# Attention phase: value-times-weight matmuls grouped over up to three key blocks, value differences formed in the value tile's own buffer, pool sizes rebalanced

A Trainium2 kernel in Tile, reviewed for correctness before it was run.

## The reference

~~~python
import math
import jax, jax.numpy as jnp
from jax import lax
import numpy as np
D_MODEL = 1024
BATCH = 1
SEQ = 2048
DEPTH = 1
N_META = 16
N_HEADS = 16
HEAD_DIM = 64
D_ATTN = N_HEADS * HEAD_DIM
D_CONV = D_MODEL
CONV_K = 31
Q_BLOCK = 128
LN_EPS = 1e-5
DEEPNORM_ALPHA = (2.0 * DEPTH) ** 0.25
DEEPNORM_BETA = (8.0 * DEPTH) ** -0.25
SPLITS = (D_ATTN, D_ATTN, D_ATTN,
          D_ATTN,
          D_CONV, D_CONV,
          D_CONV,
          D_MODEL, D_MODEL)
D_IN = sum(SPLITS)
kernel_name = "stickbreak_conformer_gated_hybrid"
def layer_norm(x, g, b):
    xf = x.astype(jnp.float32)
    mu = jnp.mean(xf, axis=-1, keepdims=True)
    var = jnp.mean(jnp.square(xf - mu), axis=-1, keepdims=True)
    return ((xf - mu) * lax.rsqrt(var + LN_EPS) * g.astype(jnp.float32)
            + b.astype(jnp.float32)).astype(x.dtype)
def stick_breaking_block(q_blk, k_pre, v_pre, q_start):
    nq, nk = q_blk.shape[2], k_pre.shape[2]
    z = jnp.einsum('bhqd,bhkd->bhqk', q_blk, k_pre).astype(jnp.float32) * (HEAD_DIM ** -0.5)
    q_pos = q_start + jnp.arange(nq)
    k_pos = jnp.arange(nk)
    mask = k_pos[None, :] < q_pos[:, None]
    log_beta = jax.nn.log_sigmoid(z)
    log_1m_beta = jnp.where(mask, log_beta - z, 0.0)
    csum = jnp.cumsum(log_1m_beta, axis=-1)
    suffix = csum[..., -1:] - csum
    attn = jnp.where(mask, jnp.exp(log_beta + suffix), 0.0)
    out = jnp.einsum('bhqk,bhkd->bhqd', attn, v_pre.astype(jnp.float32))
    return out.astype(q_blk.dtype)
def stick_breaking_attention(q, k, v):
    length = q.shape[2]
    bounds = [0, *range(N_META, length, Q_BLOCK), length]
    outs = []
    for lo, hi in zip(bounds[:-1], bounds[1:]):
        outs.append(stick_breaking_block(q[:, :, lo:hi], k[:, :, :hi], v[:, :, :hi], lo))
    return jnp.concatenate(outs, axis=2)
def causal_depthwise_conv(u, w, b):
    y = lax.conv_general_dilated(
        u, w[:, None, :].astype(u.dtype), window_strides=(1,), padding=[(CONV_K - 1, 0)],
        dimension_numbers=('NWC', 'WIO', 'NWC'), feature_group_count=u.shape[-1])
    return y + b
def hybrid_layer(x, w_in, dw_w, dw_b, conv_ln_g, conv_ln_b, w_attn_out, w_conv_out,
                 w_out, post_ln_g, post_ln_b):
    bsz, length, _ = x.shape
    proj = x @ w_in
    idx = np.cumsum(SPLITS)[:-1].tolist()
    q, k, v, z_a, u_c, g_c, z_c, gate_a, gate_c = jnp.split(proj, idx, axis=-1)
    def heads(t):
        return t.reshape(bsz, length, N_HEADS, HEAD_DIM).transpose(0, 2, 1, 3)
    o = stick_breaking_attention(heads(q), heads(k), heads(v))
    o = o.transpose(0, 2, 1, 3).reshape(bsz, length, D_ATTN)
    y_a = (o * jax.nn.silu(z_a)) @ w_attn_out
    u = u_c * jax.nn.sigmoid(g_c)
    c = causal_depthwise_conv(u, dw_w, dw_b)
    c = jax.nn.silu(layer_norm(c, conv_ln_g, conv_ln_b))
    y_c = (c * jax.nn.silu(z_c)) @ w_conv_out
    h = jax.nn.sigmoid(gate_a) * y_a + jax.nn.sigmoid(gate_c) * y_c
    out = h @ w_out
    return layer_norm(DEEPNORM_ALPHA * x + out, post_ln_g, post_ln_b)
def setup_inputs(seed: int = 0) -> dict:
    key = jax.random.key(seed)
    ks = jax.random.split(key, 16)
    f32 = jnp.float32
    x = jax.random.normal(ks[0], (BATCH, SEQ, D_MODEL), f32)
    meta_tokens = jax.random.normal(ks[1], (N_META, D_MODEL), f32)
    emb_ln_g = 1.0 + 0.02 * jax.random.normal(ks[2], (D_MODEL,), f32)
    emb_ln_b = 0.02 * jax.random.normal(ks[3], (D_MODEL,), f32)
    w_in = jax.random.normal(ks[4], (DEPTH, D_MODEL, D_IN), f32) * D_MODEL ** -0.5
    v_lo = 2 * D_ATTN
    col_scale = jnp.ones((D_IN,), f32).at[v_lo:v_lo + D_ATTN].set(DEEPNORM_BETA)
    w_in = w_in * col_scale
    dw_w = jax.random.normal(ks[5], (DEPTH, CONV_K, D_CONV), f32) * CONV_K ** -0.5
    dw_b = 0.02 * jax.random.normal(ks[6], (DEPTH, D_CONV), f32)
    conv_ln_g = 1.0 + 0.02 * jax.random.normal(ks[7], (DEPTH, D_CONV), f32)
    conv_ln_b = 0.02 * jax.random.normal(ks[8], (DEPTH, D_CONV), f32)
    w_attn_out = jax.random.normal(ks[9], (DEPTH, D_ATTN, D_MODEL), f32) * (D_ATTN ** -0.5 * DEEPNORM_BETA)
    w_conv_out = jax.random.normal(ks[10], (DEPTH, D_CONV, D_MODEL), f32) * (D_CONV ** -0.5 * DEEPNORM_BETA)
    w_out = jax.random.normal(ks[11], (DEPTH, D_MODEL, D_MODEL), f32) * (D_MODEL ** -0.5 * DEEPNORM_BETA)
    post_ln_g = 1.0 + 0.02 * jax.random.normal(ks[12], (DEPTH, D_MODEL), f32)
    post_ln_b = 0.02 * jax.random.normal(ks[13], (DEPTH, D_MODEL), f32)
    return {"x": x, "meta_tokens": meta_tokens, "emb_ln_g": emb_ln_g, "emb_ln_b": emb_ln_b,
            "w_in": w_in, "dw_w": dw_w, "dw_b": dw_b, "conv_ln_g": conv_ln_g,
            "conv_ln_b": conv_ln_b, "w_attn_out": w_attn_out, "w_conv_out": w_conv_out,
            "w_out": w_out, "post_ln_g": post_ln_g, "post_ln_b": post_ln_b}
def reference(x, meta_tokens, emb_ln_g, emb_ln_b, w_in, dw_w, dw_b, conv_ln_g, conv_ln_b,
              w_attn_out, w_conv_out, w_out, post_ln_g, post_ln_b):
    bsz = x.shape[0]
    meta = jnp.broadcast_to(meta_tokens.astype(x.dtype)[None], (bsz, N_META, x.shape[-1]))
    h = jnp.concatenate([meta, x], axis=1)
    h = layer_norm(h, emb_ln_g, emb_ln_b)
    for layer in range(DEPTH):
        h = hybrid_layer(h, w_in[layer], dw_w[layer], dw_b[layer], conv_ln_g[layer],
                         conv_ln_b[layer], w_attn_out[layer], w_conv_out[layer],
                         w_out[layer], post_ln_g[layer], post_ln_b[layer])
    return h[:, N_META:]
_first_inputs = setup_inputs
def setup_inputs(seed=0):
    import zlib
    import numpy as np
    out = dict(_first_inputs(seed))
    spreads = {}
    factors = {'meta_tokens': 8.0,
     'emb_ln_g': 2.777,
     'emb_ln_b': 2.991,
     'dw_b': 8.0,
     'conv_ln_g': 8.0,
     'conv_ln_b': 8.0,
     'post_ln_g': 2.891,
     'post_ln_b': 2.747}
    for name, (base, spread) in spreads.items():
        noise = np.random.default_rng([zlib.crc32(name.encode()), seed]).standard_normal(out[name].shape)
        drawn = base * np.exp(spread * noise) if base else spread * noise
        out[name] = __import__('jax').numpy.asarray(drawn.astype(out[name].dtype))
    for name, factor in factors.items():
        out[name] = (out[name] * factor).astype(out[name].dtype)
    return out
_narrow_inputs = setup_inputs
def setup_inputs(seed=0):
    out = dict(_narrow_inputs(seed))
    wider = {'conv_ln_g': 5.7, 'conv_ln_b': 5.87, 'post_ln_g': 3.25, 'post_ln_b': 3.25}
    for name, times in wider.items():
        mean = out[name].mean()
        out[name] = (mean + times * (out[name] - mean)).astype(out[name].dtype)
    return out
_drawn_inputs = setup_inputs
def setup_inputs(seed=0):
    import zlib
    import numpy as np
    out = dict(_drawn_inputs(seed))
    spreads = {}
    factors = {}
    for name, (base, spread) in spreads.items():
        noise = np.random.default_rng([zlib.crc32(name.encode()), seed]).standard_normal(out[name].shape)
        drawn = base * np.exp(spread * noise) if base else spread * noise
        out[name] = __import__('jax').numpy.asarray(drawn.astype(out[name].dtype))
    for name, factor in factors.items():
        out[name] = (out[name] * factor).astype(out[name].dtype)
    return out
~~~

## The kernel before

This version passed the check below.

~~~python
from contextlib import ExitStack, contextmanager
import numpy as np
import concourse.bacc as bacc
import concourse.bass as bass
import concourse.tile as tile
from concourse import mybir
from concourse._compat import with_exitstack
from concourse.bass_utils import run_bass_kernel_spmd
from concourse.masks import make_identity
F32 = mybir.dt.float32
F32R = mybir.dt.float32r
AF = mybir.ActivationFunctionType
ALU = mybir.AluOpType
PSUM = bass.MemoryType.PSUM
DRAM = bass.MemoryType.DRAM
P = 128
D = 1024
KC = D // P
SEQ = 2048
META = 16
HALF = 1024
HD = 64
NPAIR = 8
TAPS = 31
EPS = 1e-5
ALPHA = 2.0 ** 0.25
HIGH = 4000
LOW = 4000
SCALE = HD ** -0.5
XW = 1056
KM = 32 - META
FW = 1120
@with_exitstack
def tile_stickbreak_hybrid(ctx: ExitStack, tc: tile.TileContext, t, out: bass.AP):
    nc = tc.nc
    const = ctx.enter_context(tc.tile_pool(name="const", bufs=1))
    dram = ctx.enter_context(tc.tile_pool(name="dram", bufs=1, space=DRAM))
    wp = ctx.enter_context(tc.tile_pool(name="wp", bufs=2))
    xp = ctx.enter_context(tc.tile_pool(name="xp", bufs=1))
    sgp = ctx.enter_context(tc.tile_pool(name="sgp", bufs=2))
    psp = ctx.enter_context(tc.tile_pool(name="psp", bufs=2, space=PSUM))
    def bank(tag, bufs):
        return psp.tile([P, 512], F32, tag=tag, bufs=bufs, name="ps_" + tag)
    xn_d = dram.tile([SEQ, D], F32, name="xn_d")
    k_d = dram.tile([NPAIR, 2, P, META + HALF], F32R, name="k_d")
    dv_d = dram.tile([NPAIR, P, D], F32, name="dv_d")
    vm_d = dram.tile([NPAIR, P, 4 * HD], F32, name="vm_d")
    og_d = dram.tile([D, SEQ], F32, name="og_d")
    c_d = dram.tile([D, SEQ], F32, name="c_d")
    zc_d = dram.tile([D, SEQ], F32, name="zc_d")
    ga_d = dram.tile([D, SEQ], F32, name="ga_d")
    gc_d = dram.tile([D, SEQ], F32, name="gc_d")
    h_d = dram.tile([D, SEQ], F32, name="h_d")
    ident = const.tile([P, P], F32, name="ident")
    make_identity(nc, ident)
    ones = const.tile([P, P], F32, name="ones")
    nc.vector.memset(ones, 1.0 / D)
    dww = const.tile([P, KC, 32], F32, name="dww")[:, :, 0:TAPS]
    vec = const.tile([P, 4, KC], F32, name="vec")[:, 0:3, :]
    tail = const.tile([P, KC, 32], F32, name="tail")[:, :, 0:TAPS - 1]
    vlast = const.tile([P, 32], F32, name="vlast")[:, 0:NPAIR]
    @contextmanager
    def background():
        tc.cur_priority += LOW
        yield
        tc.cur_priority -= LOW
    def newton_rstd(pool, n, var, shape, eng=None):
        eng = eng or nc.vector
        ve = pool.tile(shape, F32, tag=n + "_v", name=n + "_v", bufs=1)
        nc.vector.tensor_scalar(ve, var, EPS, None, ALU.add)
        r = pool.tile(shape, F32, tag=n + "_r", name=n + "_r", bufs=1)
        nc.scalar.activation(r, ve, AF.Sqrt)
        nc.vector.reciprocal(r, r)
        q = pool.tile(shape, F32, tag=n + "_q", name=n + "_q", bufs=1)
        eng.tensor_tensor(q, r, r, ALU.mult)
        eng.tensor_tensor(q, q, ve, ALU.mult)
        nc.vector.tensor_scalar(q, q, -0.5, 1.5, ALU.mult, ALU.add)
        eng.tensor_tensor(r, r, q, ALU.mult)
        return r
    def row_stats(pool, xt, n):
        st = pool.tile([P, 2, 6], F32, tag="st", name="st", bufs=2)
        for g in range(2):
            nc.vector.bn_stats(st[0:n, g, :], xt[0:n, g * 512:(g + 1) * 512])
        mv = pool.tile([P, 2], F32, tag="mv", name="mv", bufs=2)
        nc.vector.bn_aggr(mv[0:n], st[0:n])
        ve = pool.tile([P, 1], F32, tag="rs_v", name="rs_v", bufs=2)
        nc.vector.tensor_scalar(ve[0:n], mv[0:n, 1:2], EPS, None, ALU.add)
        r = pool.tile([P, 1], F32, tag="rs_r", name="rs_r", bufs=2)
        nc.scalar.activation(r[0:n], ve[0:n], AF.Sqrt)
        nc.vector.reciprocal(r[0:n], r[0:n])
        q = pool.tile([P, 1], F32, tag="rs_q", name="rs_q", bufs=2)
        nc.vector.scalar_tensor_tensor(q[0:n], r[0:n], r[0:n], ve[0:n], ALU.mult, ALU.mult)
        nc.vector.tensor_scalar(q[0:n], q[0:n], -0.5, 1.5, ALU.mult, ALU.add)
        nc.vector.tensor_tensor(r[0:n], r[0:n], q[0:n], ALU.mult)
        return mv, r
    def norm_apply(dst, src, mv, r, g, b, n=P, cols=slice(0, D)):
        nc.vector.scalar_tensor_tensor(dst[0:n, cols], src[0:n, cols], mv[0:n, 0:1], g[0:n, cols],
                                       ALU.subtract, ALU.mult)
        nc.vector.scalar_tensor_tensor(dst[0:n, cols], dst[0:n, cols], r[0:n], b[0:n, cols],
                                       ALU.mult, ALU.add)
    def bcast(pool, src, name):
        b = pool.tile([P, D], F32, tag=name, name=name, bufs=1)
        nc.sync.dma_start(out=b, in_=src.rearrange("(o d) -> o d", o=1).broadcast_to([P, D]))
        return b
    kept = {}
    def split_w(key, src, shape=(KC, P), pool=None, bufs=2):
        wh = (pool or wp).tile([P, *shape], F32R, tag="wh", name="wh", bufs=bufs)
        wl = (pool or wp).tile([P, *shape], F32R, tag="wl", name="wl", bufs=bufs)
        if key in kept:
            for i, x in enumerate((wh, wl)):
                nc.sync.dma_start(out=x.bitcast(F32), in_=kept[key][i])
            return wh, wl
        raw = wp.tile([P, *shape], F32, tag="raw", name="raw")
        nc.sync.dma_start(out=raw, in_=src)
        nc.scalar.copy(wh, raw)
        nc.vector.tensor_tensor(wl, raw, wh.bitcast(F32), ALU.subtract)
        kept[key] = dram.tile([2, P, *shape], F32, name="kept_" + "_".join(map(str, key)))
        for i, x in enumerate((wh, wl)):
            nc.sync.dma_start(out=kept[key][i], in_=x.bitcast(F32))
        return wh, wl
    w_in = t["w_in"][0].rearrange("(k p) c -> p k c", p=P)
    def w_chunk(seg, i, **kw):
        c = seg * D + i * P
        return split_w(("in", seg, i), w_in[:, :, c:c + P], **kw)
    def mm3_steps(ps, w, xh, xl, c0, n):
        wh, wl = w
        for k in range(KC):
            xhk, xlk = xh[:, k, c0:c0 + n], xl[:, k, c0:c0 + n]
            nc.tensor.matmul(ps, wh[:, k, :], xhk, start=(k == 0), stop=False)
            nc.tensor.matmul(ps, wh[:, k, :], xlk, start=False, stop=False)
            nc.tensor.matmul(ps, wl[:, k, :], xhk, start=False, stop=(k == KC - 1))
            yield 3 * n
    def mm3(*a):
        for _ in mm3_steps(*a):
            pass
    def setup():
        with tc.tile_pool(name="setup", bufs=1) as sp:
            rows = sp.tile([TAPS, D], F32, name="rows")
            nc.sync.dma_start(out=rows, in_=t["dw_w"][0])
            vrow = sp.tile([3 * KC, P], F32, name="vrow")
            for i, n in enumerate(("dw_b", "conv_ln_g", "conv_ln_b")):
                nc.sync.dma_start(out=vrow[i * KC:(i + 1) * KC, :],
                                  in_=t[n].rearrange("o (k p) -> (o k) p", p=P))
            tp = bank("aT", 2)
            for k in range(KC):
                nc.tensor.transpose(tp[:, k * 32:k * 32 + TAPS], rows[:, k * P:(k + 1) * P], ident[0:TAPS, 0:TAPS])
            nc.vector.tensor_copy(dww, tp[:, 0:KC * 32].rearrange("p (k c) -> p k c", c=32)[:, :, 0:TAPS])
            tp = bank("aT", 2)
            nc.tensor.transpose(tp[:, 0:3 * KC], vrow, ident[0:3 * KC, 0:3 * KC])
            nc.vector.tensor_copy(vec, tp[:, 0:3 * KC].rearrange("p (a k) -> p a k", k=KC))
    def alloc_x(width):
        return [xp.tile([P, KC * XW], F32R, tag=n, name=n)[:, 0:KC * width].rearrange("p (k c) -> p k c", c=width)
                for n in ("xh", "xl")]
    def load_gb(g, b):
        for dst, src in ((g, t["emb_ln_g"]), (b, t["emb_ln_b"])):
            nc.sync.dma_start(out=dst, in_=src.rearrange("(o d) -> o d", o=1).broadcast_to([P, D]))
    def build_tile(pool, g, b, xh, xl, src, n, col, dst, xbufs, first=False):
        xt = pool.tile([P, D], F32, tag="bx", name="bx", bufs=xbufs)
        for q in range(2 if first else 1):
            c = slice(q * 512, (q + 1) * 512) if first else slice(0, D)
            nc.sync.dma_start(out=xt[0:n, c], in_=src[:, c])
        if first:
            load_gb(g, b)
        mv, r = row_stats(pool, xt, n)
        xn = xt
        norm_apply(xn, xt, mv, r, g, b, n)
        if dst is not None:
            nc.sync.dma_start(out=dst, in_=xn[0:n])
        for q in range(2):
            tp = bank("aT", 2)
            for k in range(4):
                nc.tensor.transpose(tp[:, k * n:(k + 1) * n],
                                    xn[0:n, (4 * q + k) * P:(4 * q + k + 1) * P], ident[0:n, 0:n])
            tv = tp[:, 0:4 * n].rearrange("p (k c) -> p k c", c=n)
            hi = xh[:, 4 * q:4 * q + 4, col:col + n]
            nc.scalar.copy(hi, tv)
            nc.vector.tensor_tensor(xl[:, 4 * q:4 * q + 4, col:col + n], tv, hi.bitcast(F32), ALU.subtract)
    def build(pool, hf, xh, xl, xbufs=3):
        g, b = (pool.tile([P, D], F32, tag=n, name=n, bufs=1) for n in ("eg", "eb"))
        for i in range(HALF // P):
            r0 = hf * HALF + i * P
            if i == 0 and hf == 1:
                load_gb(g, b)
            build_tile(pool, g, b, xh, xl, t["x"][0, r0:r0 + P, :], P, i * P, xn_d[r0:r0 + P, :], xbufs,
                       hf == 0 and i == 0)
        if hf == 0:
            build_tile(pool, g, b, xh, xl, t["meta_tokens"], META, HALF, None, xbufs)
    def gate_evac(ps, i, c0, n, kind):
        sg = sgp.tile([P, 512], F32, tag="sg", name="sg")
        nc.scalar.activation(sg[:, 0:n], ps, AF.Sigmoid)
        if kind == "zc":
            nc.vector.tensor_tensor(sg[:, 0:n], ps, sg[:, 0:n], ALU.mult)
        dst = {"zc": zc_d, "ga": ga_d, "gc": gc_d}[kind]
        nc.sync.dma_start(out=dst[i * P:(i + 1) * P, c0:c0 + n], in_=sg[:, 0:n])
    SEG = {"zc": 6, "ga": 7, "gc": 8}
    def gates(hf, xh, xl, items, n=512):
        for (kind, i) in items:
            w = w_chunk(SEG[kind], i)
            for c in range(0, HALF, n):
                ps = bank("mm", 2)[:, 0:n]
                mm3(ps, w, xh, xl, c, n)
                gate_evac(ps, i, hf * HALF + c, n, kind)
    def first_gates(pool, xh, xl, items, n=256):
        ws = [w_chunk(SEG[kind], i, pool=pool, bufs=len(items)) for kind, i in items]
        for c in range(0, HALF, n):
            for (kind, i), w in zip(items, ws):
                ps = bank("mm", 2)[:, 0:n]
                mm3(ps, w, xh, xl, c, n)
                gate_evac(ps, i, c, n, kind)
    def phase_a(hf, xh, xl, gate_items):
        off = META if hf == 0 else 0
        if hf == 0:
            kchunks = [(0, 352, [(0, 352, META)]), (352, 352, [(0, 352, META + 352)]),
                       (704, 336, [(0, 320, META + 704), (320, META, 0)])]
        else:
            kchunks = [(c, 512, [(0, 512, c)]) for c in (0, 512)]
        halves = [(c, 512, [(0, 512, c)]) for c in (0, 512)]
        ticks = [(m, j) for m in range(4 * hf, 4 * hf + 4) for j in range(m, -1, -1)]
        T = len(ticks)
        last0 = max(i for i, (m, j) in enumerate(ticks) if m < 4 * hf + 2)
        lasthi = max(i for i, (m, j) in enumerate(ticks) if j >= 4 * hf)
        VO = 32
        with tc.tile_pool(name=f"pa{hf}", bufs=1) as pa, tc.manual_schedule(engines={mybir.EngineType.PE}):
            d1 = pa.tile([P, FW], F32, name="d1")
            nc.gpsimd.memset(d1, 0.0)
            if hf == 0:
                vms = [pa.tile([P, 4, HD], F32, name=f"vm{i}") for i in range(2)]
                for x in vms:
                    nc.gpsimd.memset(x, 0.0)
            own = [slice(h * HD, (h + 1) * HD) for h in range(2)]
            oth = own[::-1]
            pairs = [{} for _ in range(NPAIR)]
            class Job:
                def __init__(self, seg, i, chunks, begin, evac, first=0):
                    self.seg, self.i, self.chunks, self.begin, self.evac, self.first = seg, i, chunks, begin, evac, first
                    self.cost = 3 * KC * sum(n for _, n, _ in chunks)
                    self.w = None
                def load(self):
                    if self.w is None:
                        self.w = w_chunk(self.seg, self.i)
                def steps(self):
                    st = self.begin() if self.begin else None
                    for (c, n, parts) in self.chunks:
                        ps = bank("mm", 2)[:, 0:n]
                        for cost in mm3_steps(ps, self.w, xh, xl, c, n):
                            yield cost
                        self.evac(st, ps, c, n, parts)
            def turn_v(p):
                dT = pairs[p]["dT"]
                dv = pa.tile([P, 8, P], F32, tag="dv1", name="dv1", bufs=2 - hf)
                for e in range(2):
                    tp = bank("aT", 2)
                    for b in range(4):
                        c = VO + (4 * e + b) * P
                        nc.tensor.transpose(tp[:, b * P:(b + 1) * P], dT[:, c:c + P], ident)
                    nc.scalar.copy(dv[:, 4 * e:4 * e + 4, :], tp.rearrange("p (b c) -> p b c", c=P))
                pairs[p]["dv"] = [dv]
                if hf == 0:
                    nc.sync.dma_start(out=dv_d[p], in_=dv)
            def turn_vm(p):
                tp = bank("aT", 2)
                nc.tensor.transpose(tp[0:META, 0:P], pairs[p]["dT"][:, VO - META:VO], ident)
                vm = vms[p % 2]
                for s in range(4):
                    nc.scalar.copy(vm[32 * s:32 * s + META, s, :], tp[0:META, own[s // 2]])
                pairs[p]["vm"] = vm
                nc.sync.dma_start(out=vm_d[p], in_=vm)
            def job_v(p):
                def begin():
                    vT = pa.tile([P, VO + HALF], F32, tag="vT", name="vT", bufs=1)
                    if hf == 0:
                        nc.gpsimd.memset(vT[:, VO - META - 1:VO - META], 0.0)
                    else:
                        nc.gpsimd.tensor_copy(vT[:, VO - 1:VO], vlast[:, p:p + 1])
                    return vT
                def evac(vT, ps, c, n, parts):
                    for (p0, l, d0) in parts:
                        d0 += VO - off
                        nc.scalar.copy(vT[:, d0:d0 + l], ps[:, p0:p0 + l])
                    if c + n < HALF:
                        return
                    if hf == 0:
                        nc.gpsimd.tensor_copy(vlast[:, p:p + 1], vT[:, VO + HALF - 1:VO + HALF])
                    vL = pa.tile([P, 32], F32, tag="vL", name="vL", bufs=2)[:, 0:8]
                    nc.scalar.copy(vL, vT[:, VO + P - 1:VO + HALF:P])
                    dT = pa.tile([P, VO + HALF], F32, tag="dT", name="dT", bufs=1)
                    a = VO - off
                    nc.vector.tensor_tensor(dT[:, a:], vT[:, a - 1:VO + HALF - 1], vT[:, a:], ALU.subtract)
                    pairs[p]["dT"], pairs[p]["vL"] = dT, vL
                return Job(2, p, kchunks, begin, evac)
            def job_k(p):
                def begin():
                    ka = [pa.tile([P, 32 + HALF], F32R, tag=f"ka{h}", name=f"ka{h}", bufs=2)[:, KM:] for h in range(2)]
                    ks = ka
                    if hf == 1:
                        for h in range(2):
                            nc.gpsimd.dma_start(out=ka[h], in_=k_d[p, h])
                        ks = [pa.tile([P, HALF], F32R, tag=f"kb{h}", name=f"kb{h}", bufs=2) for h in range(2)]
                    pairs[p]["k"] = (ka, ks)
                    return ks
                def evac(ks, ps, c, n, parts):
                    for (p0, l, d0) in parts:
                        for h in range(2):
                            nc.scalar.copy(ks[h][own[h], d0:d0 + l], ps[own[h], p0:p0 + l])
                        for h in range(2):
                            nc.vector.tensor_tensor(ks[h][oth[h], d0:d0 + l], ps[own[h], p0:p0 + l],
                                                    ks[h][own[h], d0:d0 + l].bitcast(F32), ALU.subtract)
                    if hf == 0 and c + n >= HALF:
                        for h in range(2):
                            nc.sync.dma_start(out=k_d[p, h].bitcast(F32), in_=ks[h].bitcast(F32))
                return Job(1, p, kchunks, begin, evac)
            def job_q(p, ci, first=0):
                def begin():
                    qs = [[pa.tile([P, 512], F32R, tag=f"q{h}{s}{ci}", name=f"q{h}{s}{ci}") for s in range(2)]
                          for h in range(2)]
                    pairs[p][f"q{ci}"] = qs
                    return qs
                def evac(qs, ps, c, n, parts):
                    for h in range(2):
                        for d in (own[h], oth[h]):
                            nc.scalar.copy(qs[h][0][d], ps[own[h]])
                    for h in range(2):
                        nc.vector.tensor_tensor(qs[h][1][own[h]], ps[own[h]], qs[h][0][own[h]].bitcast(F32),
                                                ALU.subtract)
                        nc.gpsimd.tensor_copy(qs[h][1][oth[h]], qs[h][1][own[h]].bitcast(F32))
                return Job(0, p, halves[ci:ci + 1], begin, evac, first)
            def job_z(p):
                def evac(st, ps, c, n, parts):
                    sg = sgp.tile([P, 512], F32, tag="sg", name="sg")
                    nc.scalar.activation(sg, ps, AF.Sigmoid)
                    z = pa.tile([P, 512], F32, tag="za", name="za", bufs=4)
                    nc.vector.tensor_tensor(z, ps, sg, ALU.mult)
                    pairs[p].setdefault("z", []).append(z)
                return Job(3, p, halves, None, evac)
            def job_g(kind, i):
                def evac(st, ps, c, n, parts):
                    gate_evac(ps, i, hf * HALF + c, n, kind)
                return Job(SEG[kind], i, halves, None, evac)
            def jobs_conv(i):
                pad = TAPS - 1 - off
                us = []
                def begin():
                    u = pa.tile([P, 32 + HALF], F32, tag="u", name="u", bufs=2 - hf)[:, 0:TAPS - 1 + HALF]
                    if hf == 0:
                        nc.gpsimd.memset(u[:, 0:pad], 0.0)
                    else:
                        nc.gpsimd.tensor_copy(u[:, 0:pad], tail[:, i, :])
                    us.append(u)
                def evac_g(st, ps, c, n, parts):
                    for (p0, l, d0) in parts:
                        nc.scalar.activation(us[0][:, pad + d0:pad + d0 + l], ps[:, p0:p0 + l], AF.Sigmoid)
                def evac_u(st, ps, c, n, parts):
                    u = us[0]
                    for (p0, l, d0) in parts:
                        d = u[:, pad + d0:pad + d0 + l]
                        nc.vector.tensor_tensor(d, ps[:, p0:p0 + l], d, ALU.mult)
                    if c + n < HALF:
                        return
                    if hf == 0:
                        nc.gpsimd.tensor_copy(tail[:, i, :], u[:, HALF:HALF + TAPS - 1])
                    acc = pa.tile([P, HALF], F32, tag="acc", name="acc", bufs=2 - hf)
                    with background():
                        w = HALF // 2
                        for e in range(2):
                            x = e * w
                            a = acc[:, x:x + w]
                            nc.vector.tensor_scalar(a, u[:, x:x + w], dww[:, i, 0:1], vec[:, 0, i:i + 1],
                                                    ALU.mult, ALU.add)
                            for k in range(1, TAPS):
                                nc.vector.scalar_tensor_tensor(a, u[:, x + k:x + k + w], dww[:, i, k:k + 1], a,
                                                               ALU.mult, ALU.add)
                        nc.sync.dma_start(out=c_d[i * P:(i + 1) * P, hf * HALF:(hf + 1) * HALF], in_=acc)
                return [Job(5, i, kchunks, begin, evac_g), Job(4, i, kchunks, None, evac_u)]
            live = {}
            def scores(p, i):
                m, j = ticks[i]
                diag, low = j == m, j == 0
                m0 = META if low else 0
                nk = 256 + m0
                ka, kb = pairs[p]["k"]
                kp = kb if j // 4 == hf else ka
                qs = pairs[p][f"q{(m - 4 * hf) // 2}"]
                ks0 = META + 256 * j - m0 if j < 4 else 256 * (j - 4)
                f = pa.tile([P, FW], F32, tag="f", name="f", bufs=3)
                f = f[:, 0:4 * (nk + 1)].rearrange("p (s c) -> p s c", s=4)
                live[p, i] = f
                for h in range(2):
                    z = None
                    for q in range(2):
                        if low and h + q == 2:
                            yield
                        if low or q == 0:
                            z = bank("z", 3)
                        z0 = 0 if low else q * 256
                        tq = (2 * m + q) % 4
                        tk = slice(tq * P, (tq + 1) * P)
                        for s in range(2):
                            nc.tensor.matmul(z[:, z0:z0 + nk], qs[h][s][:, tk], kp[h][:, ks0:ks0 + nk],
                                             start=(s == 0), stop=(s == 1))
                        if low:
                            nc.scalar.activation(f[:, 2 * h + q, 0:nk], z[:, 0:nk], AF.Sigmoid, scale=-SCALE)
                    if not low:
                        zv = z.rearrange("p (q c) -> p q c", q=2)
                        nc.scalar.activation(f[:, 2 * h:2 * h + 2, 0:nk], zv, AF.Sigmoid, scale=-SCALE)
                nc.gpsimd.memset(f[:, :, nk:nk + 1], 0.0)
                if diag:
                    xv = f[:, :, m0:m0 + 256].rearrange("p (h q) c -> p h q c", h=2)
                    nc.gpsimd.affine_select(out=xv, in_=xv, pattern=[[0, 2], [P, 2], [-1, 256]],
                                            compare_op=ALU.is_gt, fill=1.0, base=0,
                                            channel_multiplier=1)
                dn = d1[:, 0:4 * (nk + 1)].rearrange("p (s c) -> p s c", s=4)
                if diag:
                    nc.vector.memset(dn[:, :, nk:nk + 1], 1.0)
                else:
                    if low:
                        nc.vector.memset(d1[:, 0:4 * 257].rearrange("p (s c) -> p s c", s=4)[:, :, 256:257], 0.0)
                    nc.vector.tensor_copy(dn[:, :, nk:nk + 1], live[p, i - 1][:, :, 0:1])
                ff = f.rearrange("p s c -> p (s c)")[:, ::-1]
                dd = d1[:, 0:4 * (nk + 1)][:, ::-1]
                nc.vector.tensor_tensor_scan(ff, ff, dd, 0.0, ALU.mult, ALU.add)
                if low:
                    fm = pa.tile([P, P], F32, tag="fm", name="fm", bufs=2)
                    nc.vector.tensor_copy(fm.rearrange("p (s c) -> p s c", s=4), f[:, :, 0:32])
                    live["fm", p, i] = fm
                    nc.vector.memset(dn[:, :, nk:nk + 1], 0.0)
                yield
            def turn(p, i):
                m, j = ticks[i]
                m0 = META if j == 0 else 0
                f = live[p, i]
                aT = []
                for h in range(2):
                    tp = bank("aT", 2)
                    for blk in range(2):
                        for q in range(2):
                            if j == m and blk > q:
                                continue
                            c = m0 + blk * P
                            nc.tensor.transpose(tp[:, (2 * blk + q) * P:(2 * blk + q + 1) * P],
                                                f[:, 2 * h + q, c:c + P], ident)
                    a = pa.tile([P, 512], F32, tag="at", name="at", bufs=3)
                    if j == m:
                        nc.scalar.copy(a[:, 0:256], tp[:, 0:256])
                        nc.scalar.copy(a[:, 384:512], tp[:, 384:512])
                    else:
                        nc.scalar.copy(a, tp)
                    aT.append(a)
                return aT
            def turn_meta(fm):
                tp = bank("aT", 2)
                nc.tensor.transpose(tp[:, 0:P], fm, ident)
                a = pa.tile([P, P], F32, tag="am", name="am", bufs=2)
                nc.scalar.copy(a, tp[:, 0:P])
                return a
            def weigh(p, i, aT, am):
                m, j = ticks[i]
                if j == m:
                    live["o"] = bank("o", 1)[:, 0:256]
                o_ps = live["o"]
                dv = pairs[p]["dv"][0] if j // 4 == hf else pairs[p]["dv0"]
                for blk in range(2):
                    b8 = 2 * (j % 4) + blk
                    c = blk * P if j == m else 0
                    for h in range(2):
                        nc.tensor.matmul(o_ps[own[h], c:256], dv[:, b8, own[h]],
                                         aT[h][:, blk * 256 + c:blk * 256 + 256],
                                         start=(j == m and blk == 0), stop=False)
                if j > 0:
                    return
                vm = pairs[p]["vm"]
                for q in range(2):
                    for h in range(2):
                        nc.tensor.matmul(o_ps[own[h], q * P:(q + 1) * P], vm[:, 2 * h + q, :], am,
                                         start=False, stop=(q == 1))
                z = pairs[p]["z"][(m - 4 * hf) // 2]
                og = pa.tile([P, 256], F32, tag="og", name="og", bufs=2)
                for q in range(2):
                    b = 2 * (m % 4) + q
                    g0 = (b % 4) * P
                    qs = slice(q * P, (q + 1) * P)
                    nc.vector.scalar_tensor_tensor(og[:, qs], o_ps[:, qs], pairs[p]["vL"][:, b:b + 1], z[:, g0:g0 + P],
                                                   ALU.add, ALU.mult)
                nc.sync.dma_start(out=og_d[p * P:(p + 1) * P, m * 256:(m + 1) * 256], in_=og)
            gq = list(gate_items)
            def take(n):
                r = [job_g(*g) for g in gq[:n]]
                del gq[:n]
                return r
            prep = [job_k(0), job_q(0, 0), job_v(0), job_z(0), job_q(0, 1)] + jobs_conv(0)
            body, rest = [], []
            for p in range(NPAIR):
                a, b, n = [], [], p + 1
                if hf == 1 and p > 0:
                    a.append(job_q(p, 1))
                if n < NPAIR:
                    cv = jobs_conv(n)
                    if hf == 0:
                        a += [job_k(n), job_v(n), job_q(n, 0, last0 - 1), cv[0], cv[1], job_z(n)]
                        b += [job_q(n, 1, T - 2)] + take(1)
                    else:
                        a += [job_v(n), job_k(n)] + cv + [job_q(n, 0, last0 - 1), job_z(n)]
                        b += take(1)
                else:
                    a += take(7 if hf == 0 else 6)
                    b += take(1 if hf == 0 else 2)
                body.append(a)
                rest.append(b)
            flat = prep + [x for ab in zip(body, rest) for l in ab for x in l]
            pos = {id(x): i for i, x in enumerate(flat)}
            def run(job):
                job.load()
                nxt = flat[pos[id(job)] + 1:][:1]
                for x in nxt:
                    x.load()
                yield from job.steps()
            class Feed:
                def __init__(self, jobs):
                    self.jobs, self.left, self.cur = list(jobs), sum(x.cost for x in jobs), None
                def fill(self, cols, step=10 ** 6):
                    while cols > 0:
                        if self.cur is None:
                            if not self.jobs or self.jobs[0].first > step:
                                return
                            self.cur = run(self.jobs.pop(0))
                        n = next(self.cur, None)
                        if n is None:
                            self.cur = None
                        else:
                            cols -= n
                            self.left -= n
                def finish(self, step):
                    self.fill(10 ** 9, step)
                    assert not self.jobs and self.cur is None
            def score_all(p, i):
                with tc.high_priority(HIGH):
                    for _ in scores(p, i):
                        pass
            feed = Feed(prep[:3])
            feed.finish(0)
            score_all(0, 0)
            feed = Feed(prep[3:4])
            feed.finish(0)
            score_all(0, 1)
            feed = Feed(prep[4:])
            feed.fill(3 * KC * 300)
            turn_v(0)
            feed.fill(3 * KC * 300)
            if hf == 0:
                turn_vm(0)
            feed.finish(0)
            for p in range(NPAIR):
                if hf == 1:
                    pairs[p]["dv0"] = pa.tile([P, 8, P], F32, tag="dv0", name="dv0", bufs=1)
                    nc.sync.dma_start(out=pairs[p]["dv0"], in_=dv_d[p])
                    pairs[p]["vm"] = pa.tile([P, 4, HD], F32, tag="vmt", name="vmt", bufs=1)
                    nc.sync.dma_start(out=pairs[p]["vm"], in_=vm_d[p])
                fa, fb = Feed(body[p]), Feed(rest[p])
                for i in range(T):
                    fd, n = (fa, T - 2 - i) if i < T - 2 else (fb, T - i)
                    quota = fd.left // n
                    before = fd.left
                    with tc.high_priority(HIGH):
                        aT, am = turn(p, i), None
                    p2, i2 = (p, i + 2) if i + 2 < T else (p + 1, i + 2 - T)
                    if p2 < NPAIR:
                        with tc.high_priority(HIGH):
                            sc = scores(p2, i2)
                            next(sc)
                        if ticks[i2][1] == 0:
                            fd.fill(1536, i)
                            with tc.high_priority(HIGH):
                                next(sc)
                    if ticks[i][1] == 0:
                        with tc.high_priority(HIGH):
                            am = turn_meta(live.pop(("fm", p, i)))
                    fd.fill(3000, i)
                    with tc.high_priority(HIGH):
                        weigh(p, i, aT, am)
                    live.pop((p, i - 1), None)
                    if p + 1 < NPAIR:
                        if i == (4 if hf == 0 else lasthi + 1):
                            assert "dT" in pairs[p + 1]
                            turn_v(p + 1)
                        elif i == 5 and hf == 0:
                            turn_vm(p + 1)
                    fd.fill(quota - (before - fd.left), i)
                    if n == 1:
                        fd.finish(i)
            return gq
    def phase_b(hf, nxt, between):
        with tc.tile_pool(name=f"pb{hf}", bufs=1) as pb:
            def small(tag, bufs=2):
                return pb.tile([P, 512], F32, tag=tag, name=tag, bufs=bufs)
            def cols(s):
                return slice(hf * HALF + s * 512, hf * HALF + (s + 1) * 512)
            def conv_norm(s):
                cs = cols(s)
                d = [small(f"d{i}", 1) for i in range(KC)]
                for i in range(KC):
                    nc.sync.dma_start(out=d[i], in_=c_d[i * P:(i + 1) * P, cs])
                acc = small("cs", 1)
                nc.vector.tensor_tensor(acc, d[0], d[1], ALU.add)
                for i in range(2, KC):
                    nc.vector.tensor_tensor(acc, acc, d[i], ALU.add)
                mu = bank("z", 3)
                nc.tensor.matmul(mu, ones, acc, start=True, stop=True)
                acc = small("cs", 1)
                for i in range(KC):
                    nc.vector.tensor_tensor(d[i], d[i], mu, ALU.subtract)
                    if i == 0:
                        nc.scalar.activation(acc, d[i], AF.Square)
                    else:
                        sq = small("sq")
                        nc.scalar.activation(sq, d[i], AF.Square)
                        nc.gpsimd.tensor_tensor(acc, acc, sq, ALU.add)
                var = bank("z", 3)
                nc.tensor.matmul(var, ones, acc, start=True, stop=True)
                ve = small("sq")
                nc.vector.tensor_scalar(ve, var, EPS, None, ALU.add)
                r = small("r", 1)
                nc.scalar.activation(r, ve, AF.Sqrt)
                nc.vector.reciprocal(r, r)
                q = small("sq")
                nc.vector.tensor_tensor(q, r, r, ALU.mult)
                nc.vector.tensor_tensor(q, q, ve, ALU.mult)
                nc.vector.tensor_scalar(q, q, -0.5, 1.5, ALU.mult, ALU.add)
                nc.vector.tensor_tensor(r, r, q, ALU.mult)
                for i in range(KC):
                    zc = small("zc")
                    nc.sync.dma_start(out=zc, in_=zc_d[i * P:(i + 1) * P, cs])
                    nc.vector.tensor_tensor(d[i], d[i], r, ALU.mult)
                    nc.vector.tensor_scalar(d[i], d[i], vec[:, 1, i:i + 1], vec[:, 2, i:i + 1], ALU.mult, ALU.add)
                    nc.gpsimd.tensor_tensor(zc, zc, d[i], ALU.mult)
                    sg = small("sq")
                    nc.scalar.activation(sg, d[i], AF.Sigmoid)
                    nc.vector.tensor_tensor(d[i], zc, sg, ALU.mult)
                return d
            def split_act(srcs=None, s=0):
                hi = [pb.tile([P, 512], F32R, tag=f"ah{k}", name=f"ah{k}") for k in range(KC)]
                lo = [pb.tile([P, 512], F32R, tag=f"al{k}", name=f"al{k}") for k in range(KC)]
                for k in range(KC):
                    if srcs is None:
                        src = small("or", 4 - hf)
                        nc.sync.dma_start(out=src, in_=og_d[k * P:(k + 1) * P, cols(s)])
                    else:
                        src = srcs[k]
                    nc.scalar.copy(hi[k], src)
                    nc.vector.tensor_tensor(lo[k], src, hi[k].bitcast(F32), ALU.subtract)
                return hi, lo
            def branch(s, wname, gate_d, hi, lo, h, first):
                cs = cols(s)
                wv = t[wname][0].rearrange("(k p) c -> p k c", p=P)
                for j in range(KC):
                    wh, wl = split_w((wname, j), wv[:, :, j * P:(j + 1) * P])
                    gt = small("gt")
                    nc.sync.dma_start(out=gt, in_=gate_d[j * P:(j + 1) * P, cs])
                    ps = bank("mm", 2)
                    for k in range(KC):
                        nc.tensor.matmul(ps, wh[:, k, :], hi[k], start=(k == 0), stop=False)
                        nc.tensor.matmul(ps, wh[:, k, :], lo[k], start=False, stop=False)
                        nc.tensor.matmul(ps, wl[:, k, :], hi[k], start=False, stop=(k == KC - 1))
                    if first:
                        nc.vector.tensor_tensor(h[j], ps, gt, ALU.mult)
                    else:
                        nc.vector.tensor_tensor(gt, ps, gt, ALU.mult)
                        nc.gpsimd.tensor_tensor(h[j], h[j], gt, ALU.add)
                        nc.sync.dma_start(out=h_d[j * P:(j + 1) * P, cs], in_=h[j])
            between()
            d = conv_norm(0)
            for s in range(2):
                h = [small(f"h{j}", 1) for j in range(KC)]
                with tc.high_priority(HIGH):
                    hi, lo = split_act(None, s)
                branch(s, "w_attn_out", ga_d, hi, lo, h, True)
                with tc.high_priority(HIGH):
                    hi, lo = split_act(d)
                if s == 0:
                    d = conv_norm(1)
                branch(s, "w_conv_out", gc_d, hi, lo, h, False)
                if s == 0 and nxt is not None:
                    build(pb, hf + 1, *nxt())
    def load_wout():
        wh, wl = alloc_x(D)
        wo = t["w_out"][0]
        for k in range(KC):
            hi, lo = wh[:, k, 0:D], wl[:, k, 0:D]
            raw = wp.tile([P, D], F32, tag="raw", name="raw")
            nc.sync.dma_start(out=raw, in_=wo[k * P:(k + 1) * P, :])
            nc.scalar.copy(hi, raw)
            nc.vector.tensor_tensor(lo, raw, hi.bitcast(F32), ALU.subtract)
        return wh, wl
    def phase_c(hp, wh, wl):
        hv = h_d.rearrange("(k p) c -> p k c", p=P)
        banks = [("z", 3), ("aT", 2), ("z", 3), ("aT", 2), ("z", 3), ("o", 1), ("mm", 2), ("mm", 2)]
        with tc.tile_pool(name="pc", bufs=2) as pc:
            pg = bcast(pc, t["post_ln_g"][0], "pg")
            pbias = bcast(pc, t["post_ln_b"][0], "pbias")
            for g in range(SEQ // P):
                r0 = g * P
                raw = hp.tile([P, KC, P], F32, tag="hr", name="hr")
                nc.sync.dma_start(out=raw, in_=hv[:, :, r0:r0 + P])
                hi = hp.tile([P, KC, P], F32R, tag="hh", name="hh")
                nc.scalar.copy(hi, raw)
                lo = hp.tile([P, KC, P], F32R, tag="hl", name="hl")
                nc.vector.tensor_tensor(lo, raw, hi.bitcast(F32), ALU.subtract)
                xn = pc.tile([P, D], F32, tag="xn", name="xn", bufs=3)
                nc.sync.dma_start(out=xn, in_=xn_d[r0:r0 + P, :])
                y = pc.tile([P, D], F32, tag="y", name="y")
                for e in range(2):
                    ps = bank(*banks[(2 * g + e) % 8])
                    es = slice(e * 512, (e + 1) * 512)
                    for k in range(KC):
                        a, b = hi[:, k, :], lo[:, k, :]
                        nc.tensor.matmul(ps, a, wh[:, k, es], start=(k == 0), stop=False)
                        nc.tensor.matmul(ps, b, wh[:, k, es], start=False, stop=False)
                        nc.tensor.matmul(ps, a, wl[:, k, es], start=False, stop=(k == KC - 1))
                    nc.vector.scalar_tensor_tensor(y[:, es], xn[:, es], ALPHA, ps, ALU.mult, ALU.add)
                mv, r = row_stats(pc, y, P)
                o = pc.tile([P, D], F32, tag="ot", name="ot")
                for e in range(2):
                    cs = slice(e * 512, (e + 1) * 512)
                    norm_apply(o, y, mv, r, pg, pbias, P, cs)
                    nc.sync.dma_start(out=out[0, r0:r0 + P, cs], in_=o[:, cs])
    nxt_x = []
    def alloc_x_next():
        nxt_x.append(alloc_x(HALF))
        return nxt_x[0]
    allg = [(k, i) for k in ("zc", "ga", "gc") for i in range(KC)]
    x0 = alloc_x(XW)
    order0 = allg[8:14] + allg[0:8] + allg[14:]
    NF = 6
    with tc.tile_pool(name="bld", bufs=1) as bp:
        build(bp, 0, *x0, xbufs=2)
        first_gates(bp, *x0, order0[:NF])
        setup()
    r0 = phase_a(0, *x0, order0[NF:])
    assert all(g[0] != "zc" for g in r0)
    phase_b(0, alloc_x_next, lambda: gates(0, *x0, r0))
    x1 = nxt_x[0]
    n1 = 2
    gates(1, *x1, allg[:n1])
    r1 = phase_a(1, *x1, allg[n1:])
    assert all(g[0] != "zc" for g in r1)
    hp = ctx.enter_context(tc.tile_pool(name="hp", bufs=2))
    wo = []
    def before_b1():
        gates(1, *x1, r1)
        wo.append(load_wout())
    phase_b(1, None, before_b1)
    phase_c(hp, *wo[0])
def kernel(**inputs):
    names = ["x", "meta_tokens", "emb_ln_g", "emb_ln_b", "w_in", "dw_w", "dw_b", "conv_ln_g", "conv_ln_b",
             "w_attn_out", "w_conv_out", "w_out", "post_ln_g", "post_ln_b"]
    arrays = [np.ascontiguousarray(np.asarray(inputs[n])) for n in names]
    nc = bacc.Bacc("TRN2", target_bir_lowering=False, num_devices=1)
    aps = {n: nc.dram_tensor(n, a.shape, mybir.dt.from_np(a.dtype), kind="ExternalInput").ap()
           for n, a in zip(names, arrays)}
    out = nc.dram_tensor("out", (1, SEQ, D), F32, kind="ExternalOutput").ap()
    with tile.TileContext(nc, schedule_with_timeline_sim=True) as tc:
        tile_stickbreak_hybrid(tc, aps, out)
    res = run_bass_kernel_spmd(nc, [dict(zip(names, arrays))], core_ids=[0])
    return res.results[0]["out"]
~~~

## The change

The change runs the `weigh` matmuls in groups of up to three ticks instead of after every tick, so that TensorE switches less often between transposes, scores and weighting. A table `due` marks the last tick of each group, and `pend` holds the transposed attention blocks until then. To pay for six `at` buffers, the value differences are written back into `vT` through reversed access patterns, so the separate `dT` tile goes away, and `am` and `og` are trimmed. In the second half, `turn_v` moves to the first group end after the last use of the old `dv1`.

~~~diff
--- before.py
+++ after.py
@@ -216,8 +216,16 @@
             kchunks = [(c, 512, [(0, 512, c)]) for c in (0, 512)]
         halves = [(c, 512, [(0, 512, c)]) for c in (0, 512)]
         ticks = [(m, j) for m in range(4 * hf, 4 * hf + 4) for j in range(m, -1, -1)]
         T = len(ticks)
+        due = [0] * T
+        for m in range(4 * hf, 4 * hf + 4):
+            i, n = ticks.index((m, m)), m + 1
+            parts = -(-n // 3)
+            for g in range(parts):
+                size = n // parts + (g < n % parts)
+                i += size
+                due[i - 1] = size
         last0 = max(i for i, (m, j) in enumerate(ticks) if m < 4 * hf + 2)
         lasthi = max(i for i, (m, j) in enumerate(ticks) if j >= 4 * hf)
         VO = 32
         with tc.tile_pool(name=f"pa{hf}", bufs=1) as pa, tc.manual_schedule(engines={mybir.EngineType.PE}):
@@ -282,12 +290,12 @@
                     if hf == 0:
                         nc.gpsimd.tensor_copy(vlast[:, p:p + 1], vT[:, VO + HALF - 1:VO + HALF])
                     vL = pa.tile([P, 32], F32, tag="vL", name="vL", bufs=2)[:, 0:8]
                     nc.scalar.copy(vL, vT[:, VO + P - 1:VO + HALF:P])
-                    dT = pa.tile([P, VO + HALF], F32, tag="dT", name="dT", bufs=1)
                     a = VO - off
-                    nc.vector.tensor_tensor(dT[:, a:], vT[:, a - 1:VO + HALF - 1], vT[:, a:], ALU.subtract)
-                    pairs[p]["dT"], pairs[p]["vL"] = dT, vL
+                    nc.vector.tensor_tensor(vT[:, a:][:, ::-1], vT[:, a - 1:VO + HALF - 1][:, ::-1], vT[:, a:][:, ::-1],
+                                            ALU.subtract)
+                    pairs[p]["dT"], pairs[p]["vL"] = vT, vL
                 return Job(2, p, kchunks, begin, evac)
             def job_k(p):
                 def begin():
                     ka = [pa.tile([P, 32 + HALF], F32R, tag=f"ka{h}", name=f"ka{h}", bufs=2)[:, KM:] for h in range(2)]
@@ -437,9 +445,9 @@
                                 continue
                             c = m0 + blk * P
                             nc.tensor.transpose(tp[:, (2 * blk + q) * P:(2 * blk + q + 1) * P],
                                                 f[:, 2 * h + q, c:c + P], ident)
-                    a = pa.tile([P, 512], F32, tag="at", name="at", bufs=3)
+                    a = pa.tile([P, 512], F32, tag="at", name="at", bufs=6)
                     if j == m:
                         nc.scalar.copy(a[:, 0:256], tp[:, 0:256])
                         nc.scalar.copy(a[:, 384:512], tp[:, 384:512])
                     else:
@@ -448,9 +456,9 @@
                 return aT
             def turn_meta(fm):
                 tp = bank("aT", 2)
                 nc.tensor.transpose(tp[:, 0:P], fm, ident)
-                a = pa.tile([P, P], F32, tag="am", name="am", bufs=2)
+                a = pa.tile([P, P], F32, tag="am", name="am", bufs=1)
                 nc.scalar.copy(a, tp[:, 0:P])
                 return a
             def weigh(p, i, aT, am):
                 m, j = ticks[i]
@@ -472,9 +480,9 @@
                     for h in range(2):
                         nc.tensor.matmul(o_ps[own[h], q * P:(q + 1) * P], vm[:, 2 * h + q, :], am,
                                          start=False, stop=(q == 1))
                 z = pairs[p]["z"][(m - 4 * hf) // 2]
-                og = pa.tile([P, 256], F32, tag="og", name="og", bufs=2)
+                og = pa.tile([P, 256], F32, tag="og", name="og", bufs=2 - hf)
                 for q in range(2):
                     b = 2 * (m % 4) + q
                     g0 = (b % 4) * P
                     qs = slice(q * P, (q + 1) * P)
@@ -553,9 +561,9 @@
                     pairs[p]["dv0"] = pa.tile([P, 8, P], F32, tag="dv0", name="dv0", bufs=1)
                     nc.sync.dma_start(out=pairs[p]["dv0"], in_=dv_d[p])
                     pairs[p]["vm"] = pa.tile([P, 4, HD], F32, tag="vmt", name="vmt", bufs=1)
                     nc.sync.dma_start(out=pairs[p]["vm"], in_=vm_d[p])
-                fa, fb = Feed(body[p]), Feed(rest[p])
+                fa, fb, pend = Feed(body[p]), Feed(rest[p]), []
                 for i in range(T):
                     fd, n = (fa, T - 2 - i) if i < T - 2 else (fb, T - i)
                     quota = fd.left // n
                     before = fd.left
@@ -572,14 +580,19 @@
                                 next(sc)
                     if ticks[i][1] == 0:
                         with tc.high_priority(HIGH):
                             am = turn_meta(live.pop(("fm", p, i)))
-                    fd.fill(3000, i)
-                    with tc.high_priority(HIGH):
-                        weigh(p, i, aT, am)
+                    pend.append((i, aT, am))
+                    if due[i]:
+                        fd.fill(3000, i)
+                        assert len(pend) == due[i]
+                        with tc.high_priority(HIGH):
+                            for a in pend:
+                                weigh(p, *a)
+                        pend.clear()
                     live.pop((p, i - 1), None)
                     if p + 1 < NPAIR:
-                        if i == (4 if hf == 0 else lasthi + 1):
+                        if i == (4 if hf == 0 else next(x for x in range(lasthi, T) if due[x])):
                             assert "dT" in pairs[p + 1]
                             turn_v(p + 1)
                         elif i == 5 and hf == 0:
                             turn_vm(p + 1)
~~~

## The check

The check is the build for the chip, then a run in the instruction-level simulator with its race detector on. The run must end, and the outputs must be finite and agree with the reference within bounds. The ways it can end:

A. it passes
B. a data race: two accesses to the same memory (SBUF, PSUM or DRAM) that nothing orders, a PSUM bank conflict among them
C. a semaphore race: a wait that different increments can meet, or an increment or clear that is not ordered with a wait and can change what the wait sees
D. deadlock or hang: instructions wait on each other for ever, whether the build finds the cycle, the simulator stops, or the run times out
E. NaN or inf turns up in an output or on the way
F. wrong values: finite, but they differ from the reference by more than the check allows
G. a read of memory that was never written or still holds another tile's data, or an access out of bounds
H. the build refuses the kernel: no space, an operand or instruction that the hardware rules do not allow, or a check of the builder such as low-precision accumulation
I. the chip stops the program with an error

## The review, before the run

**Group bookkeeping.** For `hf=0` there are 10 ticks, and `due` is 1 at tick 0, 2 at 2, 3 at 5, 2 at 7 and 2 at 9. For `hf=1` there are 26 ticks, with group ends at 2, 4, 7, 10, 13, 15, 17, 20, 23 and 25 and sizes 3, 2, 3, 3, 3, 2, 2, 3, 3, 2. The sums are 10 and 26, so `assert len(pend) == due[i]` holds. Every row `m` ends on a group end and every pair ends with `pend` empty. No group crosses a change of `m`, so `live["o"]` is still allocated and drained in the old order, and the start flags in that bank are unchanged.

**`at`, bufs=6.** Each `turn` takes two tiles, and at most three ticks are pending, so six are live. The next `turn` follows the group's `weigh` matmuls in PE order, which is fixed by `manual_schedule`. ACT's copy can therefore wait for a slot without a cycle. With three buffers this would have deadlocked; six is exactly enough.

**`am`, bufs=1.** It is made only at `j == 0`, which is always a group end, so it is consumed in the same tick. `og` with one buffer in `hf=1` only waits for its own store.

**`f`, `fm`, `z`, `vL`.** `turn` and `turn_meta` still read `f` and `fm` in their own ticks. `z` and `vL` are read at `j == 0`, in the same tick as before.

**`dv1`, one buffer in `hf=1`.** `lasthi` is 21, and `weigh` for tick 21 now runs at tick 23. The old trigger, 22, would have written the new `dv1` ahead of that use. `next(x for x in range(lasthi, T) if due[x])` gives 23, and `turn_v` follows the flush in the loop body. Ticks 24 and 25 use `dv0`. `dv0` and `vmt` are reloaded only after tick 25.

**`vT`, one buffer, now alive until `turn_v` and `turn_vm`.** In `hf=0` these run at ticks 4 and 5 of pair p for pair p+1, and `job_v(p+2)` begins in pair p+1. In `hf=1` `turn_v` runs at tick 23, and the next `job_v` is again in the following pair. Pair 0 is turned before `body[0]` starts. No new `vT` is requested while older reads lie ahead in PE order.

**`dT` assertion.** In `hf=0` the quota is about 17088 columns a tick. After four ticks this is about 68000, against 49920 for `job_k` plus `job_v`. Skipping `fill(3000)` on some ticks does not lower the per-tick quota.

**In-place difference.** Element x needs old x-1 and old x. Walking downward, the reads of x happen at steps x+1 and x, never after its write. fp32 `tensor_tensor` has no 2-port mode (the Trainium skill, "VectorE: DVE Perf Modes"), so the stream is not split into halves. The `vlast` and `vL` copies precede it in code, and Tile orders them as reads before a write. Column `a - 1` (15 or 31) is written in `begin` and not overwritten. Negative steps are already used by `tensor_tensor_scan`. This shifted overlap is the place that deserves the least trust, since a builder could refuse any partial overlap.

**Space.** The outer pools take 99584 bytes per partition. `pa0` is 106624, total 206208. `pa1` is 112640, total 212224. The Trainium skill's "SBUF — State Buffer" leaves about 208 KiB, or 212992. In the version that passed, `hp` (24576) plus `pb1` (88064) also comes to 112640, so this total is already known to fit.

**Uninitialised reads.** The diagonal leaves `a[:, 256:384]` unwritten, and `weigh` skips it with `c = blk * P`.

**Numerics.** The products and the accumulation order in `o_ps` are the same as before, so the results should not move.

Chances: A 91%, B 1%, C 0.5%, D 2.5%, E 0.5%, F 1%, G 0.5%, H 2.5%, I 0.5%.

Forecast: A

## The result

The version passed the check. It also gave the right result on a Trainium2 chip.

## An earlier try

An earlier version of this change deadlocked:

~~~text
DeadlockException: Deadlock detected!
Tile xh_25663 (needed by I-25667, InstTensorCopy from kernel.py::702) is waiting for a slot of tag 'xh' (without tag= or offset=, a tile's tag is its name) of pool 'xp' (bufs=1); all of that tag's slots are held by xh_11721.
Tile raw_25673 (needed by I-25674, InstDMACopy from kernel.py::701) is waiting for a slot of tag 'raw' (without tag= or offset=, a tile's tag is its name) of pool 'wp' (bufs=2); all of that tag's slots are held by raw_25665, raw_25669.
Tile dv0_14711 (needed by I-14712, InstDMACopy from kernel.py::562) is waiting for a slot of tag 'dv0' (without tag= or offset=, a tile's tag is its name) of pool 'pa1' (bufs=1); all of that tag's slots are held by dv0_13242.
Tile vmt_14713 (needed by I-14714, InstDMACopy from kernel.py::564) is waiting for a slot of tag 'vmt' (without tag= or offset=, a tile's tag is its name) of pool 'pa1' (bufs=1); all of that tag's slots are held by vmt_13244.
Tile ka0_15075 (needed by I-15077, InstDMACopy from kernel.py::305) is waiting for a slot of tag 'ka0' (without tag= or offset=, a tile's tag is its name) of pool 'pa1' (bufs=2); all of that tag's slots are held by ka0_12747, ka0_13489.
[cut]
~~~

From that version to this one:

~~~diff
--- before.py
+++ after.py
@@ -427,7 +427,7 @@
                 dd = d1[:, 0:4 * (nk + 1)][:, ::-1]
                 nc.vector.tensor_tensor_scan(ff, ff, dd, 0.0, ALU.mult, ALU.add)
                 if low:
-                    fm = pa.tile([P, P], F32, tag="fm", name="fm", bufs=1)
+                    fm = pa.tile([P, P], F32, tag="fm", name="fm", bufs=2)
                     nc.vector.tensor_copy(fm.rearrange("p (s c) -> p s c", s=4), f[:, :, 0:32])
                     live["fm", p, i] = fm
                     nc.vector.memset(dn[:, :, nk:nk + 1], 0.0)
@@ -591,7 +591,7 @@
                         pend.clear()
                     live.pop((p, i - 1), None)
                     if p + 1 < NPAIR:
-                        if i == (4 if hf == 0 else lasthi + 1):
+                        if i == (4 if hf == 0 else next(x for x in range(lasthi, T) if due[x])):
                             assert "dT" in pairs[p + 1]
                             turn_v(p + 1)
                         elif i == 5 and hf == 0:
~~~

## Which parts matter

Each of these was run through the same check:

- the change without its part at lines 441 to 441 (from `a = pa.tile([P, 512], F32, tag="at", name="at", bufs=3)`) of the kernel before: deadlocked ("DeadlockException: Deadlock detected! / Tile vT_3149 (needed by I-3150, InstMemset from kernel.py::280) is waiting for a slot of tag 'vT' (without tag= or offset=, a tile's tag is its name) of pool 'pa0' (bufs=1); all of that tag's slots are held by vT_2031. / Tile at_2299 (needed by I-2300, InstTensorCopy from kernel.py::454) is waiting for a slot of tag 'at' (without tag= or offset=, a tile's tag is its name) of pool 'pa0' (bufs=3); all of that tag's slots are held by at_2191, at_2198, at_2292.")
- the change without its part at lines 452 to 452 (from `a = pa.tile([P, P], F32, tag="am", name="am", bufs=2)`) of the kernel before: passed the check
- the change without its part at lines 476 to 476 (from `og = pa.tile([P, 256], F32, tag="og", name="og", bufs=2)`) of the kernel before: was refused by the build ("ValueError: Not enough space for pool "pa1" with 111 kb per partition, max_allocated=0 in MemoryType.SB. There was 110.59375 kb per partition left /   Pool allocated at kernel.py:231 /   line 773, in kernel: tile_stickbreak_hybrid(tc, aps, out)")

## Why

**Six `at` buffers.** Each `turn` makes two `at` tiles, and the `weigh` matmuls that release them now come after up to three ticks. The run with `bufs=3` restored deadlocked.

Its waiter is I-2300 on line 454, which is `nc.scalar.copy(a, tp)` in the `else` branch, so the tick is off the diagonal. The same listing shows `vT` still held by vT_2031. That fits ticks 3, 4 and 5 of `hf=0`, a group of three:

- Tick 3 is `(2,2)` and takes two slots. Tick 4 is `(2,1)`; its first tile takes the third slot and its second waits.
- That second copy leaves its `aT` bank unread.
- Later in PE order, after score and feed work and the next pair's `turn_v` (called at tick 4, and able at best to pass through the other bank), comes `turn(5)`. The first head of `turn(5)` takes the other bank, and its copy queues behind the waiter.
- Its second head then has no bank, and `weigh(3)`, which would free the slots, stands behind it.

By the same count a group of two escapes, because `for a in pend` weighs the older tick first. With six slots all pending tiles fit. Four or five were not run.

**The place of `turn_v` in `hf=1`.** `dv1` has one buffer there. `lasthi` is 21, and tick 21 is weighed at the group end, tick 23. The earlier try called `turn_v` at `lasthi + 1`, tick 22, ahead of that weighing in code.

Its copies into the new `dv1` then wait for `weigh(21)`, and both of its `aT` banks stay unread. `turn(23)` needs an `aT` bank and precedes `weigh(21)` in PE order, which closes the cycle. `next(x for x in range(lasthi, T) if due[x])` gives 23, and the flush stands before `turn_v` in the loop body.

That try also had `fm` at one buffer, and the two edits were not run apart. The listing had already reached pool `pa1`. In that half the low ticks are 4, 10, 17 and 25, and each `fm` is scored two ticks ahead, so it is written after the previous one was read. By this count `fm` closes no cycle in `pa1`. The printed list is cut before any `dv1` or `at` line, so the cycle above is deduced.

**Space.** With `og` at two buffers the build wanted 111 kb for `pa1` and had 110.59375 kb. An `og` slot is 256 fp32, or 1 kb, so the version that passed needs 110 kb. Restoring `am` to two buffers adds 0.5 kb, still fits, and passed. That edit is not needed.

**Differences in place.** Element x becomes old x-1 minus old x. The `[:, ::-1]` views walk downward, so each element is read for the last time in the step that overwrites it. Walking upward, step x+1 would need an x already replaced (not run).

The copies into `vlast` and `vL` stand before the subtract, so Tile orders those reads before the write. Column `a - 1` is never overwritten. The simulator and the chip both gave right values.

**Lifetime of `vT`.** The single buffer now lives until `turn_v`, and in `hf=0` until `turn_vm` at tick 5. The next `job_v` belongs to the following pair, so its request comes later in code.

**Sums.** `due` gives sizes 1, 2, 3, 2, 2 and 3, 2, 3, 3, 3, 2, 2, 3, 3, 2. No group crosses a change of `m`, so the `o` bank sees the same order of matmuls as before.

The evidence does not isolate the in-place subtract, the grouping table or the new trigger.

## On a chip

A simulator pass leaves open whether VectorE really reads each element before the overlapping write lands. The Trainium skill's "VectorE: DVE Perf Modes" reports wrong data on trn2 for an overlapping one-source fp32 copy, whose two ports split the tensor, and gives `tensor_tensor` no such mode. The reported right result on a Trainium2 chip speaks for this shape only.

## The review in hindsight

The forecast was right. Two steps decided it: "at most three ticks are pending, so six are live", with "With three buffers this would have deadlocked", and "The old trigger, 22, would have written the new `dv1` ahead of that use." The first was borne out by the run with three buffers. The second names the edit in which the earlier, deadlocked try differed, apart from `fm`.

The space sum for `pa1` was also right: 112640 bytes is 110 kb, under the 110.59375 kb that the build reported.

Two small flaws remain. "Six is exactly enough" is shown only as enough, since four and five were not run. The slot argument stopped at the count and did not follow the two `aT` banks, which are what carry a waiting copy back to the PE stream and turn a wait into a cycle.

## What to carry to other kernels

When consumers are deferred and grouped, recount the slots of every tile they read at the largest group, and follow each waiting copy to the PSUM bank it leaves unread. Under a fixed PE order, a wait becomes a deadlock when a later PE instruction needs that bank and the freeing matmul stands behind it. Where the tile has no spare buffer and a later PE instruction would need the unread banks ahead of the freeing matmul, move a trigger written as "one tick after the last use" to the tick where that use is now issued, after the flush. Where space is this tight, check each buffer that is cut: here `og` had to give one up and `am` did not.
